# A change to a kernel

A Trainium2 kernel in raw Bass. Each change is traced through the code before it is run; then its result is given, and at the end why.

## The inputs

From the reference program:

~~~python
D_MODEL = 1024
BATCH = 1
SEQ = 128
DEPTH = 2
DEC_BATCH = 1
DEC_SEQ = 512
PAST_LEN = 128
GRID_W = 64
ROPE_BASE = 10000.0
EPS = 1e-6
Q_BLOCK = 128
DA_HEADS = 4
DA_DH = 64
DA_OUT = DA_HEADS * 2 * DA_DH
MLA_HEADS = 8
MLA_Q_RANK = 256
MLA_KV_RANK = 128
MLA_NOPE = 64
MLA_ROPE = 32
MLA_V = 64
MLA_OUT = MLA_HEADS * MLA_V
SWA_HEADS = 8
SWA_KV_HEADS = 2
SWA_DH = 64
WINDOW = 128
W_BLOCK = 128
SWA_OUT = SWA_HEADS * SWA_DH
IN_SIZES = (DA_OUT, DA_OUT, DA_OUT, MLA_Q_RANK, MLA_KV_RANK, MLA_ROPE,
            SWA_HEADS * SWA_DH, SWA_KV_HEADS * SWA_DH, SWA_KV_HEADS * SWA_DH)
IN_COLS = 3 * DA_OUT + MLA_Q_RANK + MLA_KV_RANK + MLA_ROPE + SWA_HEADS * SWA_DH + 2 * SWA_KV_HEADS * SWA_DH
N_EXPERTS = 16
EXPERT_FF = 1024
CAPACITY_FACTOR = 2
kernel_name = 'hybrid_flow_prefix_diffmla_swa_ec'
~~~

The reference program's inputs, by name, type and shape:

~~~text
x_prompt: float32 [1, 128, 1024]
x_sample: float32 [1, 512, 1024]
cache_da_k: float32 [1, 2, 128, 4, 128]
cache_da_v: float32 [1, 2, 128, 4, 128]
cache_mla_ckv: float32 [1, 2, 128, 128]
cache_mla_krope: float32 [1, 2, 128, 32]
cache_swa_k: float32 [1, 2, 128, 2, 64]
cache_swa_v: float32 [1, 2, 128, 2, 64]
c: float32 [1, 1024]
c_ctx: float32 [1024]
w_ada: float32 [2, 1024, 6144]
b_ada: float32 [2, 6144]
norm1: float32 [2, 1024]
norm2: float32 [2, 1024]
w_in: float32 [2, 1024, 2720]
da_lq1: float32 [2, 64]
da_lk1: float32 [2, 64]
da_lq2: float32 [2, 64]
da_lk2: float32 [2, 64]
da_subln: float32 [2, 128]
mla_q_norm: float32 [2, 256]
mla_w_qb: float32 [2, 256, 768]
mla_kv_norm: float32 [2, 128]
mla_w_kvb: float32 [2, 128, 1024]
swa_sink: float32 [2, 8]
w_gate: float32 [2, 1024, 3072]
w_br_da: float32 [2, 512, 1024]
w_br_mla: float32 [2, 512, 1024]
w_br_swa: float32 [2, 512, 1024]
w_o: float32 [2, 1024, 1024]
w_router: float32 [2, 1024, 16]
w_ff1: float32 [2, 16, 1024, 1024]
w_ff3: float32 [2, 16, 1024, 1024]
w_ff2: float32 [2, 16, 1024, 1024]
final_norm: float32 [1024]
~~~

## The kernel

This version passes the check below. Parts that the changes do not touch are left out, as marked.

~~~python
import math
from contextlib import ExitStack
import numpy as np
import concourse.bass as bass
from concourse import mybir
FP32 = mybir.dt.float32
FP32R = mybir.dt.float32r
ALU = mybir.AluOpType
ACT = mybir.ActivationFunctionType
AX = mybir.AxisListType
P = 128
D = 1024
KT = D // P
DEPTH = 2
NLAT, NPR, NCTX = 512, 128, 128
T = NLAT + NPR
TT = T // P
PRT = TT - 1
LT = NLAT // P
# ... lines 20 to 24 left out
DA_H, DH = 4, 64
QR, KVR, MROPE, MNOPE, MV, MH = 256, 128, 32, 64, 64, 8
MQ = MNOPE + MROPE
SW_H, SW_KV = 8, 2
# ... lines 29 to 34 left out
NE, FF = 16, 1024
CAP_L, CAP_P = 2 * NLAT // NE, 2 * NPR // NE
CAP = CAP_L + CAP_P
PAIRS = NE // 2
# ... lines 39 to 46 left out
    at, out = 0, {}
# ... lines 48 to 51 left out
CONST, CONST_COLS = _layout([
    ("ident", P), ("swap", P), ("swap32", MROPE), ("ones", P), ("mask", 4 * P),
    ("iota", CAP_L), ("parts", 2), ("tok_id", LT), ("cos64", NLAT), ("sin64", NLAT), ("cos32", NLAT), ("sin32", NLAT)])
ROWS, NROWS = _layout([
# ... lines 56 to 70 left out
    before = np.where(p[None, :] >= p[:, None], 0.0, NEG)
    after = np.where(p[None, :] <= p[:, None], 0.0, NEG)
# ... lines 73 to 95 left out
ADA_FIRST = 4
ADA = [(0, b) for b in range(12)] + [(1, b) for b in range(ADA_FIRST)] + [(1, b) for b in range(ADA_FIRST, 12)]
def chunk_plan():
    loads, frees, at = [], [], {}
# ... lines 100 to 105 left out
        at[l, name] = len(loads)
        frees.extend(block(l, kind, c0, width))
    def ada(n):
        at["ada", n] = len(loads)
        frees.extend(block(ADA[n][0], "ada", ADA[n][1] * 512))
    def gates(l, g, branch):
        for mb in range(2):
# ... lines 113 to 119 left out
    for l in range(DEPTH):
# ... lines 121 to 131 left out
            frees.append(len(loads) - 1)
        gates(l, 1, "br_mla")
        dense(l, "sw_kv", "in", SWK_AT, 2 * SW_KV * DH)
# ... lines 135 to 140 stand in the diff
            loads.append((l, "pair", 0, 0, 512))
    slots, uses = [], []
    for n in range(len(loads)):
        s = n if n < RING else slots[frees[n - RING]]
        uses.append(1 + slots.count(s))
# ... lines 146 to 153 stand in the diff
def _turns(parts):
    at, out = 0, {}
    for name, n in parts:
# ... lines 157 to 159 left out
DA_N, SW_N, MLA_N = TT * DA_H, TT * SW_H, TT * MH
MLA_GROUPS = 3 * MH
SW_P = SW_H // 2
SW_PAIRS = TT * SW_P
PAIR_MM, PAIR_T, PAIR_O = 6, 6, 8
MM, _mm_dense = _turns([
    ("norm1", 1), ("da_v", TT), ("da_q", 4), ("da_k_rot", 12), ("da_s", 2 * DA_N),
    ("da_out", 16), ("mla_in", 10), ("kr_rot", 1), ("mla_v", KEY_TILES),
    ("mla_heads", MLA_N + 3 * MH), ("mla_out", 16), ("sw_kv_rot", 7),
    ("sw_s", SW_PAIRS), ("sw_out", 16), ("o", 8), ("norm2", 1), ("router", 1), ("gather_p", 2),
    ("pairs", 0)])
MM_LAYER = _mm_dense + PAIRS * PAIR_MM
MM_USES = [(MM_LAYER + 1) // 2, MM_LAYER // 2]
assert MM_LAYER % 2 == 0
# ... lines 174 to 183 stand in the diff
O_LAYER = _o_dense + PAIRS * PAIR_O
O_USES = [O_LAYER // 2, O_LAYER // 2]
assert O_LAYER % 2 == 0 and _o_dense % 2 == 0
# ... lines 187 to 195 left out
    for t_, c_, (c0, width) in zip(turns, chunks, cols):
# ... lines 197 to 206 left out
_h_tiles("sw_kv", [SW_K, SW_V], [("sw_kv",)] * 2, _four[:2])
# ... lines 208 to 211 left out
    turn, place, c0, width = H_TILES[q]
# ... lines 213 to 235 left out
    p, o, at = {}, {}, 0
# ... lines 237 to 256 left out
def build(nc, a):
    ctx = ExitStack()
    with ctx:
# ... lines 260 to 271 left out
        ctx.enter_context(nc.sbuf_tensor("arena", [P, ARENA], FP32))
        place["end"] = 0
        def sem(name):
            return ctx.enter_context(nc.semaphore(name))
# ... lines 276 to 289 left out
        const = sb("const", [P, CONST_COLS])
        rows = sb("rows", [NROWS, P])
# ... lines 292 to 302 left out
        wr = sb("wr", [P, KT, NE])
        pos_t = sb("pos_t", [P, TT, NE])
        aff = sb("aff", [P, TT, NE])
        def c_(name, rows_=slice(0, P)):
            lo, hi = CONST[name]
            return const[rows_, lo:hi]
# ... lines 309 to 320 left out
        ident = c_("ident")
# ... lines 322 to 357 left out
        hot = view(13568, LT, 2, CAP_L)
        slot_of = view(14080, LT, PAIRS * 3)
# ... lines 360 to 364 left out
        hot_p = view(15104, NE, CAP_P)
        hotw_p = view(15360, NE, CAP_P)
# ... lines 367 to 370 left out
        lgt_e, work_e, mask_e = view(9472, T), view(10112, T), view(10752, T)
        cum_e = view(11392, T)
        ones_e, top8 = view(12032, T), view(12672, 8)
        mm = [ctx.enter_context(nc.psum_tensor(f"mm{i}", [P, 1024], FP32)) for i in range(2)]
        tp = ctx.enter_context(nc.psum_tensor("tp", [P, 1024], FP32))
# ... lines 376 to 379 left out
        mm_empty = [sem(f"mm{i}_empty") for i in range(2)]
        t_full, t_empty = sem("t_full"), sem("t_empty")
# ... lines 382 to 414 left out
        ada_full, ada_read, ada_turned, ada_done = (sem("ada_full"), sem("ada_read"), sem("ada_turned"),
                                                    sem("ada_done"))
        lg_ready, lg_e, aff_ready, pos_ready = sem("lg_ready"), sem("lg_e"), sem("aff_ready"), sem("pos_ready")
        hotp_ready, hot_ready = sem("hotp_ready"), sem("hot_ready")
# ... lines 419 to 442 left out
        def wait_mm_read(eng, l, j, e=None):
            eng.wait_ge(mm_empty[j % 2], mm_count(l, j, e) + 1)
        def wait_t_full(eng, l, j, e=None):
            eng.wait_ge(t_full, t_count(l, j, e))
        def wait_t_empty(eng, l, j, e=None):
            eng.wait_ge(t_empty, t_count(l, j, e))
# ... lines 449 to 502 left out
        def _(sp):
# ... lines 504 to 522 left out
            for l in range(DEPTH):
# ... lines 524 to 529 left out
                for name, src in (("final", a["final_norm"]), ("c", a["c"][0]), ("c_ctx", a["c_ctx"])):
                    lo, hi = ROWS[name]
                    sp.dma_start(rows[lo:hi, :], src.rearrange("(r c) -> r c", c=P)).then_inc(small_in, 16)
# ... lines 533 to 540 left out
                def load(i):
                    of, kind, k0, c0, width = CHUNKS[i]
                    sp.wait_ge(chunks_free, i + 1)
                    sp.dma_start(chunk_target(kind, chunk(i), width),
                                 chunk_source(of, kind, k0, c0, width)).then_inc(slot_in[SLOT[i]], 16)
# ... lines 546 to 553 left out
                sp.dma_start(da_v[:, LT, :], a["cache_da_v"][0, l].rearrange("t h d -> t (h d)")).then_inc(ctx_vin, 16)
                sp.dma_start(wr[:, :, :], a["w_router"][l].rearrange("(k p) e -> p k e", p=P)).then_inc(wr_in, 16)
                for i in range(first + RING, AT[l, "da_q"]):
                    load(i)
                sp.wait_ge(x_ready, l * 2 + 1)
                sp.dma_start(a["x_spill"], x[:, :, :]).then_inc(x_spilled, 16)
                for i in range(max(first + RING, AT[l, "da_q"]), AT[l, "sw_kv"]):
                    load(i)
                wait_mm_full(sp, l, MM["mla_out"] + 1)
                sp.dma_start(sw_v[:, LT, :],
                             a["cache_swa_v"][0, l].rearrange("t h d -> t (h d)")).then_inc(sw_vin, 16)
                for i in range(AT[l, "sw_kv"], AT[l, "pairs"] - 1):
                    load(i)
                wait_mm_full(sp, l, MM["sw_out"] + 14)
                for n, tiles in enumerate((slice(0, 2), slice(2, KT))):
                    sp.dma_start(x[:, tiles, :], a["x_spill"][:, tiles, :]).then_inc(x_back[n], 16)
                load(AT[l, "pairs"] - 1)
                with sp.Fori(0, PAIRS) as e:
                    i = AT[l, "pairs"]
                    hidden = [("w_ff1", 0), ("w_ff3", 0), ("w_ff1", 512), ("w_ff3", 512)]
                    out = [("w_ff2", 0), ("w_ff2", 512)]
                    for half, blocks in ((0, hidden), (1, hidden), (0, out), (1, out)):
# ... lines 576 to 583 left out
            sp.dma_start(a["y_sample"][0].rearrange("(t p) c -> p t c", p=P), tok[:, 0:LT, :]).then_inc(y_sent, 16)
            sp.dma_start(a["y_prompt"][0], tok[:, PRT, :]).then_inc(y_sent, 16)
# ... lines 586 to 589 left out
        def _(pool):
            pool.sem_inc(chunks_free, RING)
            pool.sem_inc(small_free, 1)
            for s in (*mm_empty, t_empty, *o_empty):
                pool.sem_inc(s, 1)
            pool.sem_inc(ye_stored, 32)
            for l in range(DEPTH):
                def consumed(turn, n, e=None):
                    wait_mm_full(pool, l, turn, e)
                    pool.sem_inc(chunks_free, n)
                def ada_consumed(blocks):
                    for n in blocks:
                        pool.wait_ge(ada_full, n + 1)
                        pool.sem_inc(chunks_free, 2)
# ... lines 604 to 628 left out
                for i in range(MLA_N):
# ... lines 630 to 632 left out
                    pool.wait_ge(ml_weight, l * MLA_N + i + 1)
# ... lines 634 to 639 left out
                for u in range(SW_PAIRS):
                    width = len(sw_tiles(u // SW_P)[0]) * P
                    pool.wait_ge(sw_weight, l * SW_PAIRS + u + 1)
# ... lines 643 to 645 left out
                    last.then_inc(sw_scaled, 1)
                for mb in range(2):
                    ada_consumed(gate_blocks(l, 2, mb))
# ... lines 649 to 654 stand in the diff
                    pool.indirect_dma_start(x_rows, None, a["h_rows"], bass.IndirectOffsetOnAxis(slot_row, 0))\
                        .then_inc(x_rows_in, 16)
                def pair(e, last_pair=False):
                    for n in range(PAIR_CHUNKS):
                        pool.wait_ge(w_ready, pair_part(l, e, n * UNITS + UNITS - 1))
                        pool.sem_inc(chunks_free, 1)
                        if n == after(SLOTS_AT) + 1 and not last_pair:
                            fetch(e + 1)
                pool.wait_ge(rows_stored, 16 * LT * (l + 1))
                pool.dma_start(tokens, a["const"][:, CONST_COLS:]).then_inc(tokens_in, 16)
# ... lines 665 to 672 left out
                pool.sem_inc(last_even, 1)
        @block.tensor
        def _(pe):
            pe.wait_ge(const_in, 16)
            pe.wait_ge(x_in, 32)
            for t in range(TT):
                pe.wait_ge(t_empty, t + 1)
                for k in range(KT):
                    last = pe.transpose(tp[:, k * P:(k + 1) * P], tok[:, t, k * P:(k + 1) * P], ident)
                last.then_inc(t_full, 1)
# ... lines 683 to 709 left out
            def ada_begin(n):
                if n >= 2:
                    pe.wait_ge(ada_done, n - 1)
                for half in range(2):
                    i = AT["ada", n] + half
                    wait_chunk(pe, i)
                    for kk in range(HALF):
                        last = pe.matmul(oo[n % 2][32 * kk:32 * (kk + 1), 0:512], c_t[:, half * HALF + kk, :],
                                         chunk(i)[:, kk, :], start=(half == 0), stop=(half == 1),
                                         tile_position=(0, 32 * kk))
                last.then_inc(ada_full, 1)
            def ada_turn(n):
                pe.wait_ge(ada_read, n + 1)
                for m in range(4):
                    last = pe.matmul(oo[n % 2][:, 2 * m:2 * m + 2], ada_sum[:, m * P:(m + 1) * P], c_("parts"),
                                     start=(m == 0), stop=(m == 3), skip_group_check=True)
                last.then_inc(ada_turned, 1)
# ... lines 727 to 755 left out
            def branch_out(l, g, turn, o_hi_, o_lo_, turned, q0):
                begin, _, ada_turns, _ = ada_plan(l, g)
# ... lines 758 to 800 left out
            for l in range(DEPTH):
# ... lines 802 to 908 left out
                wait_chunks(l, AT[l, "qb"], 2)
# ... lines 910 to 918 left out
                def project_head(hd, piece):
# ... lines 920 to 926 left out
                    elif piece == 1:
                        for lo, hi in ((0, 512), (512, KEYS)):
                            last = pe.matmul(mm[j % 2][0:MNOPE, lo:hi], wkvb[:, hd, 0:MNOPE], ckv[:, lo:hi],
                                             start=True, stop=True)
                        last.then_inc(mm_full[j % 2], 1)
# ... lines 932 to 938 stand in the diff
                pe.transpose(tp[:, P:P + MROPE], ml_k[0][MNOPE:MQ, T:KEYS],
                             ident[MNOPE:MQ, MNOPE:MQ]).then_inc(t_full, 1)
# ... lines 941 to 957 left out
                def mla_turn(i):
                    n = 5 if i % TT < LT else 1
                    pe.wait_ge(ml_scaled, l * MLA_N + i + 1)
                    wait_t_empty(pe, l, TR["mla"] + i)
                    for b in range(n):
                        last = pe.transpose(tp[:, b * P:(b + 1) * P], ml_p[i % 3][:, b * P:(b + 1) * P], ident)
                    last.then_inc(t_full, 1)
                def mla_values(i):
# ... lines 966 to 968 left out
                    for m in range(2 if t < LT else 1):
                        wait_t_read(pe, l, TR["mla"] + i - m)
# ... lines 971 to 983 left out
                def mla_turned():
                    pe.wait_ge(o_lo_ready, l * PER_LAYER["o_lo"] + 4)
                    wait_o_read(pe, l, OO["mla"] + MLA_GROUPS - 2)
                    wait_o_read(pe, l, OO["mla"] + MLA_GROUPS - 1)
                branch_out(l, 1, MM["mla_out"], ob_hi, ob_lo[1], mla_turned, H_AT["mla_gate"])
                wait_t_empty(pe, l, TR["sw_ctx"])
                pe.transpose(tp[:, 0:P], ctx_in[:, 224:352], ident).then_inc(t_full, 1)
                def sw_rotate(m):
# ... lines 992 to 995 left out
                    pe.matmul(mm[j % 2][:, 0:NLAT], c_("swap"), src, start=True, stop=True).then_inc(mm_full[j % 2], 1)
                for q in range(2):
                    sw_rotate(2 * q)
                    sw_rotate(2 * q + 1)
                    product_h(l, H_AT["sw_kv"] + q)
                sw_rotate(4)
                wait_mm_read(pe, l, SW_V)
                wait_t_empty(pe, l, TR["sw_vt"])
                for t in range(TT):
                    last = pe.transpose(tp[:, t * P:(t + 1) * P], sw_vraw[:, t * P:(t + 1) * P], ident)
# ... lines 1006 to 1012 stand in the diff
                def sw_score(u):
                    t, p = divmod(u, SW_P)
                    g = 2 * p // (SW_H // SW_KV)
                    j = MM["sw_s"] + u
                    tiles, _ = sw_tiles(t)
# ... lines 1018 to 1030 left out
                def sw_turn(u):
                    tiles, _ = sw_tiles(u // SW_P)
                    j = TR["sw"] + u
                    pe.wait_ge(sw_scaled, l * SW_PAIRS + u + 1)
# ... lines 1035 to 1039 left out
                    last.then_inc(t_full, 1)
                def sw_values(u):
                    t, p = divmod(u, SW_P)
                    g = 2 * p // (SW_H // SW_KV)
                    tiles, _ = sw_tiles(t)
                    o = OO["sw"] + u
                    wait_t_read(pe, l, TR["sw"] + u)
                    pe.wait_ge(sw_turned_odd, l * SW_PAIRS + u + 1)
# ... lines 1048 to 1060 left out
                def sw_turned():
                    pe.wait_ge(o_lo_ready, l * PER_LAYER["o_lo"] + 8)
                    wait_o_read(pe, l, OO["sw"] + SW_PAIRS - 2)
                    wait_o_read(pe, l, OO["sw"] + SW_PAIRS - 1)
                branch_out(l, 2, MM["sw_out"], ob_hi, ob_lo[2], sw_turned, H_AT["sw_gate"])
                for m in range(KT):
# ... lines 1067 to 1088 stand in the diff
                    last = pe.transpose(tp[0:NE, t * P:(t + 1) * P], aff[:, t, :], ident)
                last.then_inc(t_full, 1)
                for t in range(TT):
                    wait_t_empty(pe, l, TR["h_tok"] + t)
# ... lines 1093 to 1103 stand in the diff
                    j = MM["gather_p"] + g
                    wait_mm_empty(pe, l, j)
                    for k in range(4):
                        last = pe.matmul(mm[j % 2][:, k * SLOTS_P:(k + 1) * SLOTS_P],
                                         tok[:, PRT, (4 * g + k) * P:(4 * g + k + 1) * P],
                                         hot_p.rearrange("p e s -> p (e s)"), start=True, stop=True)
                    last.then_inc(mm_full[j % 2], 1)
                wait_t_empty(pe, l, TR["hot_p"])
                for g in range(2):
# ... lines 1113 to 1125 stand in the diff
                    for k in range(KT):
                        last = pe.transpose(tp[:, k * P:(k + 1) * P], x_rows[:, k * P:(k + 1) * P], ident)
                    last.then_inc(t_full, 1)
                def combine(k, of):
                    if k == 0:
                        pe.wait_ge(ye_done, l * PAIRS + of + 1)
                    j = OO["pairs"] + k
                    wait_o_empty(pe, l, j, of)
# ... lines 1134 to 1171 left out
                def turn_hidden(q, turn, e):
                    half, n = q // 2, q % 2
                    rows_ = ROWS_OF[half]
                    pe.wait_ge(hid_ready, (l * PAIRS + e) * 4 + (q + 1))
                    pe.sem_inc(mm_empty[job_turn(q) % 2], 1)
# ... lines 1177 to 1181 left out
                    last.then_inc(t_full, 1)
                def pair(e, before=None, last_pair=False):
                    pe.wait_ge(xe_ready, l * PAIRS + e + 1)
                    for q in (AF0, AF1, BF0, BF1):
                        job(q, e, last_pair, before)
                    wait_t_read(pe, l, T_AF1, e)
# ... lines 1188 to 1195 stand in the diff
                pair(PAIRS - 1, PAIRS - 2, True)
                if l + 1 < DEPTH:
                    pe.wait_ge(small_in, SMALL_LOADS[l + 1] * 16)
                    wait_t_empty(pe, l, TR["cols_next"])
                    pe.transpose(tp[:, 0:NROWS], rows[:, :], ident[0:NROWS, 0:NROWS]).then_inc(t_full, 1)
                for k in range(KT):
                    j = OO["pairs"] + k
                    wait_o_empty(pe, l, j, PAIRS - 1)
# ... lines 1204 to 1214 left out
                last.then_inc(t_full, 1)
# ... lines 1216 to 1232 left out
        def _(act):
# ... lines 1234 to 1254 left out
            def hi_of_tile(l, q):
                _, c, c0, width = h_tile(l, q)
# ... lines 1257 to 1265 left out
            def ada_copy(n):
                act.wait_ge(ada_full, n + 1)
                if n >= 1:
                    act.wait_ge(ada_turned, n)
                copy(ada_sum[:, :], oo[n % 2][:, :]).then_inc(ada_read, 1)
# ... lines 1271 to 1282 left out
            def gates(l, g, turn, turned, q0):
                _, copied, _, _ = ada_plan(l, g)
# ... lines 1285 to 1307 left out
            for l in range(DEPTH):
# ... lines 1309 to 1362 left out
                def da_exps(i):
                    maps, _ = da_maps(i)
# ... lines 1365 to 1465 left out
                hi_of_tile(l, H_AT["sw_kv"] + 1)
# ... lines 1467 to 1482 left out
                def sw_exps(u):
                    width = len(sw_tiles(u // SW_P)[0]) * P
                    j = MM["sw_s"] + u
                    for m in range(2):
                        act.wait_ge(nm_ready, l * NM_LAYER + (MLA_N + 2 * u + m + 1))
                        act.activation(sw_p[u % 3][m][:, 0:width], mm[j % 2][:, m * 512:m * 512 + width], ACT.Exp,
                                       bias=sw_slot(u, "neg", m), accum_out=sw_slot(u, "sum", m))
                    act.wait_ge(sw_sink_in, l * SW_PAIRS + u + 1)
                    act.activation(sw_slot(u, "sink", 0, 2), sw_slot(u, "sink", 0, 2), ACT.Exp)
                    act.drain()
                    act.sem_inc(mm_empty[j % 2], 1)
                    act.sem_inc(sw_summed, 1)
                def sw_turn_even(u):
                    width = len(sw_tiles(u // SW_P)[0]) * P
                    wait_t_full(act, l, TR["sw"] + u)
                    copy(pt[:, 0, 0:width], tp[:, 0:width]).then_inc(t_empty, 1)
# ... lines 1499 to 1503 left out
                wait_o_full(act, l, OO["sw"] + SW_PAIRS - 1)
                hi_of_tile(l, H_AT["sw_gate"])
                wait_o_read(act, l, OO["sw"] + SW_PAIRS - 2)
                wait_o_read(act, l, OO["sw"] + SW_PAIRS - 1)
# ... lines 1508 to 1510 left out
                def o_tile(k):
                    if k + 1 < KT:
# ... lines 1513 to 1526 stand in the diff
                for g in range(2):
                    j = MM["gather_p"] + g
                    wait_mm_full(act, l, j)
                    copy(xe_p[:, 4 * g:4 * g + 4, :],
                         mm[j % 2][:, :].rearrange("p (k s) -> p k s", k=4)).then_inc(mm_empty[j % 2], 1)
                wait_t_full(act, l, TR["hot_p"])
                copy(hotw_pt.rearrange("p g s -> p (g s)"), tp[:, 0:2 * P]).then_inc(t_empty, 1)
# ... lines 1534 to 1547 left out
                def hi_of_tokens(turn, e):
                    wait_t_full(act, l, turn, e)
                    v = tp[:, :].rearrange("p (k s) -> p k s", k=KT)
                    copy(x_hi[0][:, :, LAT_OF[0]], v[:, :, 0:CAP_L])
                    copy(x_hi[1][:, :, LAT_OF[1]], v[:, :, CAP_L:]).then_inc(xhi_ready, 1)
# ... lines 1553 to 1569 left out
                def outputs(q, e, last_pair):
# ... lines 1571 to 1575 left out
                    if half == 0:
                        act.wait_ge(ye_stored, 32 * (l * PAIRS + e) + 32)
                    copy(ye_pr[PR_OF[half], :], mm[j % 2][PR_OF[half], :]).then_inc(ye_pr_out, 1)
                    act.drain()
                    act.dma_start(a["ye_pr"][2 * e + half], ye_pr[PR_OF[half], :]).then_inc(ye_stored, 16)
                def pair(e, before=None, last_pair=False):
                    for n in range(2, PAIR_CHUNKS if last_pair else PAIR_CHUNKS + 2):
# ... lines 1583 to 1601 left out
                        if n == after(ROWS_AT) and not last_pair:
                            hi_of_tokens(T_GATHER, e)
                            hi_of_prompt(e + 1)
                        if n == 21:
# ... lines 1606 to 1612 stand in the diff
                    act.activation(stat[0:1, 62:63], const[0:1, 0:1], ACT.Silu)
                    pair(e, e - 1)
                pair(PAIRS - 1, PAIRS - 2, True)
                outputs(BO, PAIRS - 1, True)
                if l + 1 < DEPTH:
                    wait_t_full(act, l, TR["cols_next"])
                    copy(cols[:, :], tp[:, 0:NROWS]).then_inc(t_empty, 1)
                    act.drain()
                    act.sem_inc(cols_ready, 1)
                for k in range(KT):
                    if k == 2:
                        act.wait_ge(ye_stored, 32 * PAIRS * l + (32 * PAIRS + 32))
                        act.dma_start(ye_ptok, a["ye_pr"].rearrange("e s c -> (e s) c")
                                      .rearrange("(g p) c -> p g c", p=P)).then_inc(ye_back, 16)
                    wait_o_read(act, l, OO["pairs"] + k, PAIRS - 1)
# ... lines 1628 to 1632 left out
            for t in range(TT):
                wait_t_full(act, DEPTH, t)
                copy(tok[:, t, :], tp[:, :]).then_inc(t_empty, 1)
            act.drain()
            act.sem_inc(y_ready, 2)
        @block.vector
        def _(dve):
            def tt(out, in0, in1, op):
                return dve.tensor_tensor(out, in0, in1, op)
# ... lines 1642 to 1648 left out
            def refine_rstd(l, turn, n, width, meanwhile=None):
                wait_mm_full(dve, l, turn)
                ts(tmp[2][:, :], mm[turn % 2][:, 0:T], 1.0 / width, ALU.mult, EPS, ALU.add).then_inc(var_ready, 1)
                dve.drain()
                dve.sem_inc(mm_empty[turn % 2], 1)
                if meanwhile is not None:
                    meanwhile()
                dve.wait_ge(r0_ready, l * PER_LAYER["r0_ready"] + (n + 1))
                tt(tmp[2][:, :], tmp[2][:, :], rstd[:, :], ALU.mult)
                dve.drain()
                tt(tmp[2][:, :], tmp[2][:, :], rstd[:, :], ALU.mult)
                dve.drain()
                ts(tmp[2][:, :], tmp[2][:, :], -0.5, ALU.mult, 1.5, ALU.add)
                dve.drain()
                tt(rstd[:, :], rstd[:, :], tmp[2][:, :], ALU.mult)
                dve.drain()
# ... lines 1665 to 1682 left out
            def lo_of_tile(l, q):
                _, c, c0, width = h_tile(l, q)
# ... lines 1685 to 1689 left out
            def ada_keep(n):
                b = ADA[n][1]
                row = (ROWS["b_next"] if ADA[n][0] > 0 and b < ADA_FIRST else ROWS["b_ada"])[0] + 4 * b
                dve.wait_ge(ada_turned, n + 1)
                tt(mod[:, 4 * b:4 * b + 4, :], oo[n % 2][:, 0:8].rearrange("p (m g) -> p m g", g=2),
                   cols[:, row:row + 4].unsqueeze(2).to_broadcast([P, 4, 2]), ALU.add).then_inc(ada_done, 1)
            def make_gain(n, name):
                lo, hi = ROWS[name]
                for g in range(2):
                    stt(gain[:, n, :, g], mod[:, 24 * n + 8:24 * n + 16, g], 1.0, cols[:, lo:hi], ALU.add, ALU.mult)
                dve.drain()
# ... lines 1701 to 1713 left out
            def merge(l, g, turn, first, q0, turned=None):
                _, _, _, kept = ada_plan(l, g)
# ... lines 1716 to 1755 left out
            for l in range(DEPTH):
# ... lines 1757 to 1913 left out
                def mla_turn_odd(i):
                    wait_t_full(dve, l, TR["mla"] + i)
                    dve.tensor_copy(pt[:, 1, 0:T], tp[:, 0:T]).then_inc(t_empty, 1)
# ... lines 1917 to 1928 left out
                for s in range(MLA_N + 3):
                    if 1 <= s <= MLA_N:
                        mla_weight(s - 1)
                    if s < MLA_N:
# ... lines 1933 to 1936 left out
                        neg_max(l, mla_s(s), T if t < LT else P, s % 8).then_inc(nm_ready, 1)
                        if turned:
                            rope_head(hd + 1, 1)
                    if s >= 3 and (s - 3) % TT in (1, 3, PRT):
                        mla_keep(s - 3)
                    if 2 <= s < MLA_N + 2 and (s - 2) % TT in (1, 3):
                        mla_turn_odd(s - 2)
# ... lines 1944 to 1950 stand in the diff
                    if m == 1:
                        lo_of_tile(l, H_AT["sw_kv"] + 1)
                dve.drain()
                wait_t_read(dve, l, TR["sw_ctx"])
# ... lines 1955 to 1979 left out
                def sw_weights(u):
                    dve.wait_ge(sw_summed, l * SW_PAIRS + u + 1)
# ... lines 1982 to 1984 left out
                def sw_turn_odd(u):
                    width = len(sw_tiles(u // SW_P)[0]) * P
                    wait_t_full(dve, l, TR["sw"] + u)
# ... lines 1988 to 1993 left out
                for s in range(SW_PAIRS + 3):
# ... lines 1995 to 1998 left out
                    if s < SW_PAIRS:
# ... lines 2000 to 2002 left out
                dve.drain()
                dve.sem_inc(small_free, 1)
# ... lines 2005 to 2010 stand in the diff
                    j = MM["o"] + m
                    if m + 1 < KT:
# ... lines 2013 to 2017 left out
                    last.then_inc(mm_empty[j % 2], 1)
                    if m >= 2:
# ... lines 2020 to 2040 stand in the diff
                dve.tensor_reduce(stat[:, 0:TT], aff[:, :, :], AX.X, ALU.add)
                dve.drain()
                dve.reciprocal(stat[:, 0:TT], stat[:, 0:TT])
# ... lines 2044 to 2059 stand in the diff
                    dve.tensor_tensor_scan(cum_e[e16, lo:hi], ones_e[e16, lo:hi], mask_e[e16, lo:hi], 0.0,
                                           ALU.mult, ALU.add)
                dve.drain()
                tt(cum_e[e16, :], cum_e[e16, :], mask_e[e16, :], ALU.mult)
                dve.drain()
                ts(cum_e[e16, :], cum_e[e16, :], -1.0, ALU.add).then_inc(pos_ready, 1)
# ... lines 2066 to 2077 stand in the diff
                    for half in range(2):
# ... lines 2079 to 2086 stand in the diff
                    dve.tensor_copy(slot_tok, tp[:, 0:1])
                    for half in range(2):
                        rows_ = slice(half * CAP_L, (half + 1) * CAP_L)
                        last = dve.tensor_copy(aff_next[rows_, :], tp[rows_, 1 + half:2 + half])
                    last.then_inc(t_empty, 1)
                    dve.drain()
                    dve.sem_inc(slots_ready, 1)
                def spread(k, of):
                    j = OO["pairs"] + k
                    wait_o_full(dve, l, j, of)
                    stt(x[:, k, 0:NLAT], oo[j % 2][:, :], mod[:, 40 + k, 0:1], x[:, k, 0:NLAT], ALU.mult, ALU.add)\
                        .then_inc(o_empty[j % 2], 1)
                def outputs(q, e, last_pair):
# ... lines 2100 to 2102 left out
                    dve.wait_ge(ye_hi_ready, (l * PAIRS + e) * 2 + (half + 1))
# ... lines 2104 to 2106 left out
                    if half == 1:
                        dve.sem_inc(ye_done, 1)
                    dve.wait_ge(ye_pr_out, (l * PAIRS + e) * 2 + (half + 1))
                    dve.sem_inc(mm_empty[j % 2], 1)
# ... lines 2111 to 2119 left out
                def lo_of_tokens(turn, e, of):
                    dve.wait_ge(xhi_ready, (l * PAIRS + of) * 2 + 1)
                    v = tp[:, :].rearrange("p (k s) -> p k s", k=KT)
                    for half in range(2):
                        cs = LAT_OF[half]
                        last = tt(x_lo[half][:, :, cs], v[:, :, half * CAP_L:(half + 1) * CAP_L],
                                  f(x_hi[half][:, :, cs]), ALU.subtract)
                    last.then_inc(t_empty, 1)
# ... lines 2128 to 2142 left out
                def lo_of_hidden(q, e):
# ... lines 2144 to 2146 left out
                    tt(hid_lo[q // 2][:, 4 * n:4 * n + 4, 0:rows_],
                       tp[:, 0:512].rearrange("p (k s) -> p k s", k=4)[:, :, 0:rows_],
                       f(hid_hi[q // 2][:, 4 * n:4 * n + 4, 0:rows_]), ALU.subtract).then_inc(t_empty, 1)
                def pair(e, before=None, last_pair=False):
                    for n in range(2, PAIR_CHUNKS if last_pair else PAIR_CHUNKS + 2):
# ... lines 2152 to 2176 left out
                        if n == after(ROWS_AT) and not last_pair:
                            lo_of_tokens(T_GATHER, e, e + 1)
                            lo_of_prompt(e + 1)
# ... lines 2180 to 2197 stand in the diff
                    pair(e, e - 1)
                pair(PAIRS - 1, PAIRS - 2, True)
                outputs(BO, PAIRS - 1, True)
                for k in range(KT):
                    spread(k, PAIRS - 1)
# ... lines 2203 to 2206 left out
                dve.sem_inc(last_odd, 1)
# ... lines 2208 to 2212 left out
                for s in (t_empty, x_ready, layer_free):
                    dve.sem_inc(s, 1)
# ... lines 2215 to 2246 left out
~~~

## The check

Each version is built for the chip and then run in the instruction-level simulator with its race detector on. The run must end, and the outputs must be finite and agree with the reference within bounds. A version can fail by a data race, a semaphore race, a deadlock, NaN or inf, wrong values, a read of memory that it has not written, or a refusal by the build. The simulator fills memory that was never written with NaN and refuses most reads of bytes that still belong to an earlier tile. The race detector takes semaphore waits and drains, with what follows from them, as order. Queue order serves between TensorE's matmuls and transposes, except in the row-tile case below; on another engine it does not order a compute instruction's write after an earlier compute instruction's read, whatever the distance. It also counts as data races, when nothing orders them, two engines on one PSUM bank and 32-partition quadrant, reads included; two matmuls from different row tiles of one tiling mode into one bank and quadrant; and two Pool instructions in which different Q7 cores both read or both write the same 16 partitions, the cores being counted from each operand's start partition. A wait on an engine's compute instruction covers its earlier compute instructions. Most reads of SBUF or PSUM bytes last written under another tensor's name are refused, padding included.

## Change 1, to the kernel above

~~~diff
--- before.py
+++ after.py
@@ -135,6 +135,8 @@
         gates(l, 2, "br_swa")
         for b in range(2):
             dense(l, ("o", b), "o", b * 512)
+        for n in late_blocks(l):
+            ada(n)
         at[l, "pairs"] = len(loads)
         for _ in range(PAIRS * PAIR_CHUNKS):
             frees.append(len(loads))
@@ -146,8 +148,10 @@
         slots.append(s)
     return loads, at, slots, uses
 def gate_blocks(l, g, mb):
-    n = ADA_FIRST + 12 * l + 4 * g + 2 * mb
-    return range(n, n + 2) if n < len(ADA) else range(0)
+    n = ADA_FIRST + 12 * l + 2 * g + mb
+    return range(n, n + 1)
+def late_blocks(l):
+    return range(10, 12 + ADA_FIRST) if l == 0 else range(22, 24)
 CHUNKS, AT, SLOT, USE = chunk_plan()
 assert PAIR_CHUNKS % RING == 0
 PAIR_CHUNKS = 2 * 12
@@ -174,10 +178,10 @@
 T_BEFORE = TT + 1
 TR, _t_dense = _turns([
     ("da_ctx", 1), ("da_new", 1), ("da", DA_N + TT), ("mla_ctx", 1), ("mla_new", 1),
-    ("mla", MLA_N), ("sw_ctx", 1), ("sw_vt", 1), ("sw_new", 1), ("sw", SW_PAIRS), ("lg", 1), ("aff", 1), ("h_tok", TT),
-    ("pos", 1), ("hot_p", 1), ("pairs", 0)])
-T_AF0, T_AF1, T_SLOTS, T_BF0, T_BF1, T_GATHER = [TR["pairs"] + 2 + n for n in range(PAIR_T)]
-TR["cols_next"] = _t_dense + PAIRS * PAIR_T
+    ("mla", MLA_N), ("sw_ctx", 1), ("sw_vt", 1), ("sw_new", 1), ("sw", SW_PAIRS), ("aff", 1), ("h_tok", TT),
+    ("pos", 1), ("slots", 1), ("hot_p", 1), ("rows", 1), ("pairs", 0)])
+T_AF0, T_AF1, T_SLOTS, T_BF0, T_BF1, T_GATHER = [TR["pairs"] + n for n in range(PAIR_T)]
+TR["cols_next"] = _t_dense + PAIRS * PAIR_T - 2
 TR["combine_p"] = TR["cols_next"] + 1
 T_LAYER = TR["combine_p"] + 1
 OO, _o_dense = _turns([("da", DA_N), ("mla", MLA_GROUPS), ("sw", SW_PAIRS), ("pairs", 0)])
@@ -649,6 +653,7 @@
                     consumed(MM["sw_out"] + 8 * mb + 7, 3)
                 consumed(MM["o"] + 3, 2)
                 consumed(MM["o"] + 7, 2)
+                ada_consumed(late_blocks(l))
                 def fetch(of):
                     pool.wait_ge(slots_ready, l * PAIRS + of + 1)
                     pool.sem_inc(pool_waited, 1)
@@ -932,7 +937,7 @@
                     else:
                         pe.matmul(mm[j % 2][MNOPE:MQ, 0:NLAT], c_("swap32", slice(MNOPE, MQ)),
                                   ml_q[hd % 2][MNOPE:MQ, 0:NLAT], start=True, stop=True).then_inc(mm_full[j % 2], 1)
-                pe.wait_ge(ada_done, ADA_FIRST + 12 * l + 4)
+                pe.wait_ge(ada_done, ADA_FIRST + 12 * l + 2)
                 pe.wait_ge(kr_ready, l + 1)
                 wait_t_empty(pe, l, TR["mla_new"])
                 pe.transpose(tp[:, 0:P], ckv[:, T:KEYS], ident)
@@ -1006,7 +1011,7 @@
                 last.then_inc(t_full, 1)
                 wait_t_empty(pe, l, TR["sw_new"])
                 pe.transpose(tp[:, 0:P], sw_kraw[:, T:KEYS], ident).then_inc(t_full, 1)
-                pe.wait_ge(ada_done, ADA_FIRST + 12 * l + 8)
+                pe.wait_ge(ada_done, ADA_FIRST + 12 * l + 4)
                 pe.wait_ge(sw_roped, l + 1)
                 pe.wait_ge(sw_vin, l * 16 + 16)
                 wait_t_read(pe, l, TR["sw_vt"])
@@ -1067,22 +1072,33 @@
                     if m % 4 == 0:
                         wait_chunks(l, AT[l, ("o", m // 4)], 2)
                     product_h(l, H_AT["o"] + m, (lambda k: pe.wait_ge(mg_ready, l * KT + (k + 1))) if m == 0 else None)
-                pe.wait_ge(ada_done, min(ADA_FIRST + 12 * l + 12, len(ADA)))
+                def find_slots(turn, e, of):
+                    pe.wait_ge(hot_ready, l * PAIRS + of + 1)
+                    wait_t_empty(pe, l, turn, e)
+                    for t in range(LT):
+                        last = pe.matmul(tp[:, 0:3], hot[:, t, :, :].rearrange("p a s -> p (a s)"),
+                                         slot_of[:, t, bass.ds(3 * of, 3)], start=(t == 0), stop=(t == LT - 1))
+                    last.then_inc(t_full, 1)
+                late = list(late_blocks(l))
+                ada_begin(late[0])
                 norm_of_x(l, MM["norm2"], l + 2)
+                ada_turn(late[0])
+                ada_begin(late[1])
+                if len(late) > 2:
+                    ada_begin(late[2])
+                ada_turn(late[1])
                 pe.wait_ge(wr_in, l * 16 + 16)
                 j = MM["router"]
                 wait_mm_empty(pe, l, j)
                 for k in range(KT):
                     pe.wait_ge(h_ready, l * 2 * KT + (KT + k + 1))
-                    for lo, hi in ((0, 512), (512, T)):
-                        last = pe.matmul(mm[j % 2][0:NE, lo:hi], wr[:, k, :], h[:, k, lo:hi],
-                                         start=(k == 0), stop=(k == KT - 1))
+                    for t in range(TT):
+                        last = pe.matmul(mm[j % 2][:, t * NE:(t + 1) * NE], h[:, k, t * P:(t + 1) * P], wr[:, k, :],
+                                         start=(k == 0 and t == 0), stop=(k == KT - 1 and t == TT - 1),
+                                         skip_group_check=True)
                 last.then_inc(mm_full[j % 2], 1)
-                wait_mm_read(pe, l, j)
-                wait_t_empty(pe, l, TR["lg"])
-                for t in range(TT):
-                    last = pe.transpose(tp[:, t * NE:(t + 1) * NE], lgt_e[0:NE, t * P:(t + 1) * P], ident[0:NE, 0:NE])
-                last.then_inc(t_full, 1)
+                if len(late) > 2:
+                    ada_turn(late[2])
                 pe.wait_ge(aff_ready, l + 1)
                 wait_t_empty(pe, l, TR["aff"])
                 for t in range(TT):
@@ -1093,11 +1109,17 @@
                     for k in range(KT):
                         last = pe.transpose(tp[:, k * P:(k + 1) * P], h[:, k, t * P:(t + 1) * P], ident)
                     last.then_inc(t_full, 1)
+                    if t < len(late) - 3:
+                        ada_begin(late[t + 3])
+                    if 1 <= t < len(late) - 2:
+                        ada_turn(late[t + 2])
+                pe.wait_ge(ada_done, late[-1] + 1)
                 pe.wait_ge(pos_ready, l + 1)
                 wait_t_empty(pe, l, TR["pos"])
                 for t in range(TT):
                     last = pe.transpose(tp[:, t * NE:(t + 1) * NE], cum_e[0:NE, t * P:(t + 1) * P], ident[0:NE, 0:NE])
                 last.then_inc(t_full, 1)
+                find_slots(TR["slots"], None, 0)
                 pe.wait_ge(hotp_ready, l + 1)
                 wait_t_read(pe, l, TR["h_tok"] + TT - 1)
                 for g in range(2):
@@ -1113,13 +1135,6 @@
                     last = pe.transpose(tp[:, g * P:(g + 1) * P],
                                         hotw_p.rearrange("p e s -> p (e s)")[:, g * P:(g + 1) * P], ident)
                 last.then_inc(t_full, 1)
-                def find_slots(turn, e, of):
-                    pe.wait_ge(hot_ready, l * PAIRS + of + 1)
-                    wait_t_empty(pe, l, turn, e)
-                    for t in range(LT):
-                        last = pe.matmul(tp[:, 0:3], hot[:, t, :, :].rearrange("p a s -> p (a s)"),
-                                         slot_of[:, t, bass.ds(3 * of, 3)], start=(t == 0), stop=(t == LT - 1))
-                    last.then_inc(t_full, 1)
                 def turn_rows(turn, e, of):
                     pe.wait_ge(x_rows_in, 16 * (l * PAIRS + of + 1))
                     wait_t_empty(pe, l, turn, e)
@@ -1188,8 +1203,7 @@
                     job(AO, e, last_pair)
                     wait_t_read(pe, l, t_bf0(last_pair) + 1, e)
                     job(BO, e, last_pair)
-                find_slots(TR["pairs"], None, 0)
-                turn_rows(TR["pairs"] + 1, None, 0)
+                turn_rows(TR["rows"], None, 0)
                 pair(0)
                 with pe.Fori(1, PAIRS - 1) as e:
                     pair(e, e - 1)
@@ -1513,14 +1527,21 @@
                         hi_of_tile(l, H_AT["o"] + k + 1)
                     wait_mm_read(act, l, MM["o"] + k)
                 squares_of_x(sq_ready, sq_used, l * PER_LAYER["sq_used"] + 1, o_tile)
+                late = list(late_blocks(l))
                 load_log()
+                ada_copy(late[0])
                 first_rstd(l, 3)
+                ada_copy(late[1])
                 shifts(l, 1, 24)
+                if len(late) > 2:
+                    ada_copy(late[2])
                 act.wait_ge(lg_ready, l + 1)
                 act.activation(aff[:, :, :], aff[:, :, :], ACT.Exp).then_inc(lg_e, 1)
                 for t in range(TT):
                     wait_t_full(act, l, TR["h_tok"] + t)
                     copy(tok[:, t, :], tp[:, :]).then_inc(t_empty, 1)
+                    if t < len(late) - 3:
+                        ada_copy(late[t + 3])
                     if t < LT:
                         act.drain()
                         act.dma_start(a["h_rows"][t * P:(t + 1) * P, :], tok[:, t, :]).then_inc(rows_stored, 16)
@@ -1606,7 +1627,7 @@
                             outputs(AO, e, last_pair)
                 hi_of_chunk(0, 0)
                 hi_of_chunk(1, 0)
-                hi_of_tokens(TR["pairs"] + 1, None)
+                hi_of_tokens(TR["rows"], None)
                 hi_of_prompt(0)
                 pair(0)
                 with act.Fori(1, PAIRS - 1) as e:
@@ -1944,7 +1965,6 @@
                 lo_of_tile(l, H_AT["mla_gate"])
                 lo_of_out(l, 1, ml_o)
                 merge(l, 1, MM["mla_out"], False, H_AT["mla_gate"])
-                make_gain(1, "norm2")
                 for m in range(5):
                     dst = sw_q[:, m, 0:NLAT] if m < 4 else sw_kraw[:, 0:NLAT]
                     rope(l, SW_ROT[m], dst, slice(0, P), c_("cos64"), c_("sin64"), tmp[m % 2])
@@ -2005,6 +2025,7 @@
                 lo_of_tile(l, H_AT["sw_gate"])
                 lo_of_out(l, 2, sw_q)
                 merge(l, 2, MM["sw_out"], False, H_AT["sw_gate"])
+                make_gain(1, "norm2")
                 for m in range(KT):
                     if m in (0, 2):
                         dve.wait_ge(x_back[m // 2], l * 16 + 16)
@@ -2020,21 +2041,24 @@
                         add_squares(m - 1, sq_ready, l * PER_LAYER["sq_ready"] + 3, sq_used)
                 add_squares(KT - 1, sq_ready, l * PER_LAYER["sq_ready"] + 3, sq_used)
                 dve.sem_inc(x_ready, 1)
-                refine_rstd(l, MM["norm2"], 3, D)
+                late = list(late_blocks(l))
+                refine_rstd(l, MM["norm2"], 3, D, lambda: ada_keep(late[0]))
                 scale_h(1)
+                ada_keep(late[1])
                 for v in (x_hi[1], x_lo[1]):
                     dve.memset(v[:, :, CAP_P:P - CAP_L].bitcast(FP32), 0.0)
                 e16 = slice(0, NE)
                 dve.memset(ones_e[e16, :], 1.0)
+                for t in range(LT):
+                    at = slot_of[:, t, :].rearrange("p (e c) -> p e c", c=3)
+                    dve.tensor_copy(at[:, :, 0:1], c_("tok_id")[:, t:t + 1].unsqueeze(1).to_broadcast([P, PAIRS, 1]))
                 j = MM["router"]
                 wait_mm_full(dve, l, j)
-                dve.tensor_copy(lgt_e[e16, :], mm[j % 2][e16, 0:T]).then_inc(mm_empty[j % 2], 1)
-                wait_t_full(dve, l, TR["lg"])
-                lg = tp[:, 0:TT * NE].rearrange("p (t e) -> p t e", e=NE)
+                lg = mm[j % 2][:, 0:TT * NE].rearrange("p (t e) -> p t e", e=NE)
                 dve.tensor_reduce(stat[:, 0:TT], lg, AX.X, ALU.max)
                 dve.drain()
                 tt(aff[:, :, :], lg, stat[:, 0:TT].unsqueeze(2).to_broadcast([P, TT, NE]), ALU.subtract)\
-                    .then_inc(t_empty, 1)
+                    .then_inc(mm_empty[j % 2], 1)
                 dve.drain()
                 dve.sem_inc(lg_ready, 1)
                 dve.wait_ge(lg_e, l + 1)
@@ -2044,16 +2068,26 @@
                 dve.drain()
                 tt(aff[:, :, :], aff[:, :, :], stat[:, 0:TT].unsqueeze(2).to_broadcast([P, TT, NE]), ALU.mult)\
                     .then_inc(aff_ready, 1)
+                dve.drain()
+                for t in range(LT):
+                    at = slot_of[:, t, :].rearrange("p (e c) -> p e c", c=3)
+                    dve.tensor_copy(at[:, :, 1:3], aff[:, t, :].rearrange("p (e c) -> p e c", c=2))
+                if len(late) > 2:
+                    ada_keep(late[2])
                 dve.wait_ge(v_sent, l * 32 + 32)
                 wait_t_full(dve, l, TR["aff"])
                 dve.tensor_copy(work_e[e16, :], tp[e16, 0:T]).then_inc(t_empty, 1)
                 dve.drain()
                 for lo, hi, rounds in ((0, NLAT, CAP_L // 8), (NLAT, T, CAP_P // 8)):
-                    for _ in range(rounds):
+                    for n in range(rounds):
+                        if hi == NLAT and n in (4, 7) and len(late) > 2:
+                            ada_keep(late[3 if n == 4 else 4])
                         dve.max(top8[e16, :], work_e[e16, lo:hi])
                         dve.drain()
                         dve.match_replace(work_e[e16, lo:hi], top8[e16, :], work_e[e16, lo:hi], -1.0)
                         dve.drain()
+                if len(late) > 2:
+                    ada_keep(late[5])
                 ts(mask_e[e16, :], work_e[e16, :], 0.0, ALU.is_lt)
                 dve.drain()
                 for lo, hi, _ in groups:
@@ -2066,12 +2100,6 @@
                 wait_t_full(dve, l, TR["pos"])
                 dve.tensor_copy(pos_t[:, :, :], tp[:, 0:TT * NE].rearrange("p (t e) -> p t e", e=NE)).then_inc(t_empty, 1)
                 dve.drain()
-                lo, _ = CONST["iota"]
-                tt(hot_p, const[:, lo:lo + CAP_P].unsqueeze(1).to_broadcast([P, NE, CAP_P]),
-                   pos_t[:, PRT, :].unsqueeze(2).to_broadcast([P, NE, CAP_P]), ALU.is_equal)
-                dve.drain()
-                tt(hotw_p, hot_p, aff[:, PRT, :].unsqueeze(2).to_broadcast([P, NE, CAP_P]), ALU.mult)\
-                    .then_inc(hotp_ready, 1)
                 def f(v):
                     return v.bitcast(FP32)
                 def select(of):
@@ -2079,8 +2107,7 @@
                         last = tt(hot[:, :, half, :], c_("iota").unsqueeze(1).to_broadcast([P, LT, CAP_L]),
                                   pos_t[:, 0:LT, bass.ds(2 * of + half, 1)].to_broadcast([P, LT, CAP_L]),
                                   ALU.is_equal)
-                    if not isinstance(of, int) or of > 0:
-                        last.then_inc(hot_ready, 1)
+                    last.then_inc(hot_ready, 1)
                 def slots(turn, e, of):
                     wait_t_full(dve, l, turn, e)
                     dve.tensor_copy(slot_row, tp[:, 0:1])
@@ -2180,18 +2207,17 @@
                         if n == 21:
                             outputs(AO, e, last_pair)
                 select(0)
-                for t in range(LT):
-                    at = slot_of[:, t, :].rearrange("p (e c) -> p e c", c=3)
-                    dve.tensor_copy(at[:, :, 1:3], aff[:, t, :].rearrange("p (e c) -> p e c", c=2))
-                    dve.tensor_copy(at[:, :, 0:1], c_("tok_id")[:, t:t + 1].unsqueeze(1).to_broadcast([P, PAIRS, 1]))
-                dve.drain()
-                dve.sem_inc(hot_ready, 1)
-                slots(TR["pairs"], None, 0)
+                lo, _ = CONST["iota"]
+                tt(hot_p, const[:, lo:lo + CAP_P].unsqueeze(1).to_broadcast([P, NE, CAP_P]),
+                   pos_t[:, PRT, :].unsqueeze(2).to_broadcast([P, NE, CAP_P]), ALU.is_equal)
+                slots(TR["slots"], None, 0)
+                tt(hotw_p, hot_p, aff[:, PRT, :].unsqueeze(2).to_broadcast([P, NE, CAP_P]), ALU.mult)\
+                    .then_inc(hotp_ready, 1)
                 dve.tensor_copy(aff_slot, aff_next)
                 lo_of_chunk(0, 0)
                 lo_of_chunk(1, 0)
                 dve.wait_ge(tokens_in, l * 16 + 16)
-                lo_of_tokens(TR["pairs"] + 1, None, 0)
+                lo_of_tokens(TR["rows"], None, 0)
                 lo_of_prompt(0)
                 pair(0)
                 with dve.Fori(1, PAIRS - 1) as e:
~~~

### Trace

1. Hunks in order.
- Chunk plan: `ada(n)` for the late blocks goes between the `o` chunks and `AT[l,"pairs"]`.
- `gate_blocks` gives one block per half; `late_blocks` gives 10..15 (l=0) and 22..23 (l=1).
- `TR`: `lg` leaves, `slots` and `rows` enter.
- Pool: `ada_consumed(late_blocks(l))` follows the two `o` releases.
- PE: `ada_done` waits become +2 and +4. `find_slots` moves up, late begins and turns are interleaved, and the router is computed token-major in one `mm` bank.
- ACT: late `ada_copy` calls; `TR["rows"]`.
- DVE: `make_gain(1)` moves later, late `ada_keep` calls are added, `lg` is read from `mm`, `slot_of` is filled earlier, and `select(0)` always increments.
- SP: no hunk.

2. Block coverage. With n = 4 + 12l + 2g + mb, l=0 gives 4..9, then late 10..15. For l=1 it gives 16..21, then late 22, 23. All 24 entries occur once and in order. The waits 4+2=6 and 4+4=8 match blocks 5 and 7 kept. `make_gain(1)` reads `mod` 32..39, blocks 8 and 9, now kept during `merge(l, 2, ...)`. It stands after that merge. Whether a drain separates it from the last keep is in left-out lines.

3. T turns. The old dense total plus the two special turns plus 48 minus 2 gave `_t_dense + 48`. The new dense total is one larger, and `_t_dense + 48 - 2` yields a count one smaller than the old, which is right after losing `lg`. PE order is pos, slots, hot_p, rows; DVE and ACT drain them in that order. The numbering agrees.

4. Router. Per bank, the 80 columns start with one `start=(k == 0 and t == 0)`. The Trainium skill's PSUM page says this clears the bits of the whole bank on the written quadrants, and later writes with clear bits overwrite. So t=1..4 at k=0 overwrite, and k=1..7 add. The output [128, 16] per t is legal. `mm_empty` is now incremented by the subtraction, which follows the `tensor_reduce` read. Sound.

5. `slot_of` and `hot`. The copy of `aff` follows a drain. `select(0)`'s last instruction increments `hot_ready`, and a wait on it covers the earlier `slot_of` writes. `hotw_p` reads `hot_p` after `slots`, whose body ends with `dve.drain()`. Closed. The arena neighbours of 14080..14175 at the earlier time are not printed.

6. Late ADA handshakes, l=0.
- PE begins 10 with `ada_done` >= 9; ACT copies 10; PE turns it. Begin 11 needs 10 done, which holds.
- Begin 12 needs `ada_done` >= 11, supplied by `ada_keep(10)` in the `meanwhile` of `refine_rstd`, before the `r0_ready` wait.
- ACT copies 11 after `first_rstd`, and copies 12 before Exp.
- Begin 13 needs 12 done (block 11), begin 14 needs 13 done (block 12), and begin 15 needs `ada_done` >= 14, supplied by the keep at n==4 of the top-8 rounds.
- Turn 15 falls at t=3, and the last keep takes it.
No cycle among PE, ACT and DVE. For l=1, begins 22 and 23 work and the loop conditions are false.

7. Can the chunks themselves arrive? SP is unchanged: `for i in range(AT[l, "sw_kv"], AT[l, "pairs"] - 1): load(i)` comes first. Only then come `wait_mm_full(sp, l, MM["sw_out"] + 14)` and the `x_back` DMAs, then `load(AT[l, "pairs"] - 1)`. Each `load(i)` does `sp.wait_ge(chunks_free, i + 1)`, and `chunks_free` starts at RING.
Let S be the index of the first `o` chunk. The two `o` blocks take 4 chunks (`consumed(MM["o"] + 3, 2)` and `+ 7, 2`). The late blocks for l=0 take 6 * 2 = 12. So `AT[0,"pairs"]` = S + 16, where it was S + 4. The loop now runs to i = S + 14 and needs `chunks_free` >= S + 15. Before the change it ended at S + 2, needing S + 3.

8. What is free by then? Everything before `o` releases S chunks, giving S + RING. The next release is `consumed(MM["o"] + 3, 2)`, which waits for the fourth `o` product. The `mm` pair alternates, so product m=2 needs m=0 read out by DVE. DVE at m=0 begins with `if m in (0, 2): dve.wait_ge(x_back[m // 2], l * 16 + 16)`, ahead of its read of `mm`. `x_back` is sent by SP only after the load loop. So the loop must finish with S + RING, which requires RING >= 15.

9. How large is RING? Its line is left out, but `assert PAIR_CHUNKS % RING == 0` with 24 chunks allows 12, or 24, and smaller divisors. An ADA chunk holds 4 blocks of 512 fp32 per partition, 8 KiB: `kk` runs to HALF with 32*kk inside 128 partitions and 8 k-tiles in two halves. A ring of 24 would take 192 KiB. The `scratch` buffer behind `view` reaches at least 15360 + 256 = 15616 columns, 61 KiB. Together that exceeds the roughly 208 KiB usable, before x or tok. So RING is at most 12.
With RING = 12, load(S + 12) needs S + 13 and sees S + 12. With RING = 8 it stops at load(S + 8).

10. Does another path break the cycle? The Pool releases are in program order, and `ada_consumed(late_blocks(l))` stands after both `o` releases. PE reaches `ada_begin(late[0])` only after all eight `o` products. No other engine sends `x_back`. The cycle is SP waits Pool, Pool waits PE's product o+3, PE waits DVE's read of product 0, DVE waits SP's `x_back`. It is schedule-independent.

11. For l=1 the late chunks are only 4: the loop ends at i = S + 6, needing S + 7, which RING = 8 or 12 would satisfy. Layer 0 stops first.

12. Weighing. The certain fault is the layer-0 wait cycle through `chunks_free` and `x_back`. The possible faults (a missing drain before `make_gain`, arena overlap of `slot_of` or `ada_sum`) rest on unseen lines; the first would occur slightly earlier, but nothing printed shows it. The forecast is that the run halts in layer 0 at the start of the `o` products.

Verdict before the run: it deadlocks (chance of passing: 6 in 100).

### Result

The version deadlocked.

~~~text
DeadlockException: Deadlock detected!
simulate(): machine quiescent with 41 timeline(s) still parked — deadlock:
  core 0 I-1004: parked on SemWait { wait: SyncWait { sync_type: semaphore, id: 108, ant_name: Some("mm1_full"), wait_mode: sem_ge_imm, wait_value: Some(111), wait_reg: None }, receive_overhead_ns: 8 }
  core 0 I-16507: parked on SemWait { wait: SyncWait { sync_type: semaphore, id: 109, ant_name: Some("mm0_empty"), wait_mode: sem_ge_imm, wait_value: Some(111), wait_reg: None }, receive_overhead_ns: 8 }
  core 0 I-21036: parked on SemWait { wait: SyncWait { sync_type: semaphore, id: 180, ant_name: Some("x_back0"), wait_mode: sem_ge_imm, wait_value: Some(16), wait_reg: None }, receive_overhead_ns: 11 }
  core 0 I-269: parked on SemWait { wait: SyncWait { sync_type: semaphore, id: 106, ant_name: Some("chunks_free"), wait_mode: sem_ge_imm, wait_value: Some(59), wait_reg: None }, receive_overhead_ns: 0 }
  core 0 I-6439: parked on SemWait { wait: SyncWait { sync_type: semaphore, id: 185, ant_name: Some("dw_ready"), wait_mode: sem_ge_imm, wait_value: Some(87), wait_reg: None }, receive_overhead_ns: 29 }
[cut]
~~~

## Trying a fix

Steps 7 to 10 found it: `I-269` waits for `chunks_free` 59 in `load(58)`, while `I-21036` waits for `x_back0` 16; the message is cut. Repair: end the first load loop before the last `o` chunk again and load the late chunks after `x_back`.

~~~diff
--- before.py
+++ after.py
@@ -567,10 +567,11 @@
                 sp.dma_start(sw_v[:, LT, :],
                              a["cache_swa_v"][0, l].rearrange("t h d -> t (h d)")).then_inc(sw_vin, 16)
-                for i in range(AT[l, "sw_kv"], AT[l, "pairs"] - 1):
+                for i in range(AT[l, "sw_kv"], AT[l, ("o", 1)] + 1):
                     load(i)
                 wait_mm_full(sp, l, MM["sw_out"] + 14)
                 for n, tiles in enumerate((slice(0, 2), slice(2, KT))):
                     sp.dma_start(x[:, tiles, :], a["x_spill"][:, tiles, :]).then_inc(x_back[n], 16)
-                load(AT[l, "pairs"] - 1)
+                for i in range(AT[l, ("o", 1)] + 1, AT[l, "pairs"]):
+                    load(i)
                 with sp.Fori(0, PAIRS) as e:
                     i = AT[l, "pairs"]
~~~

The loop again stops after three `o` chunks, so `x_back` no longer depends on the `o` products. The later loop loads the last `o` chunk and then the late chunks, each in index order, as `o` and then `ada_consumed` release slots. The order of loads is unchanged. Faults that the deadlock hid may show: an arena overlap of `slot_of`, `ada_sum` or `x_rows`, now used at other times, rests on left-out lines. Passing is somewhat more likely than not. Chance of passing: 72 in 100.

The patched version passed the check.

The pass confirms that the loads behind `x_back` end the wait cycle and that none of the feared overlaps fails the check; the patched version was not run on a chip. The patch cures the fault and keeps the whole change. It gives up the loading of the last `o` chunk and of the late chunks ahead of the `x_back` DMAs, not all of which the ring could hold in layer 0. Layer 1 shares the patched loop.

## Why change 1 failed

A load loop may run ahead of another DMA only as far as slots are released without that DMA. The rule comes from the code's own semaphore waits. Before the change, `AT[l, "pairs"] - 1` was the last `o` chunk, so the loop stopped three chunks into `o`, within what earlier releases and the ring allowed. No timing enters, so a chip would hang on the same cycle (not run).

The trace in hindsight. Steps 7 and 8 decided it: SP's load loop against the `x_back` wait. The result confirms the stop in layer 0.

In step 7, `S` is to be read in each version on its own. By the two forms of `gate_blocks`, the change moves six ADA blocks of layer 0, 12 chunks, from before the `o` chunks to behind them. So `S` falls by 12 and `AT[0, "pairs"]` itself stays the same.

Step 9 rested on a left-out line for RING, bounded by an estimate of space. The message gives the awaited count but not RING itself. The doubts about the drain before `make_gain` and the arena overlap were not borne out: the patched version keeps those lines and passes the same check.

To carry over. When chunks are added to a shared load plan or moved within it, recheck every issuing loop bounded by a plan index: no load placed before another DMA may wait for a release that itself depends on that DMA.
